# A change to a kernel

A Trainium2 kernel in raw Bass. Each change is traced through the code before it is run; then its result is given, and at the end why.

## The inputs

From the reference program:

~~~python
D_MODEL = 1024
BATCH = 1
SEQ = 256
DEPTH = 2
HEAD_DIM = 64
BRANCH_WIDTH = 256
N_BRANCH = 4
SB_HEADS = 4
Q_BLOCK = 128
S5_GROUPS = 16
S5_GROUP_CH = 16
S5_STATE = 64
S5_WIDTH = S5_GROUPS * S5_GROUP_CH
GLA_HEADS = 4
GLA_DK = 32
GLA_DV = 64
GLA_GATE_RANK = 16
GLA_GATE_NORM = 16.0
GLA_CHUNK = 64
DSA_HEADS = 4
DSA_PATTERNS = ((128, 1), (512, 4), (2048, 16))
DSA_BLOCK = 128
ROPE_THETA = 10000.0
D_FF = 2816
RMS_EPS = 1e-6
IN_SPLITS = (
    3 * SB_HEADS * HEAD_DIM,
    S5_WIDTH,
    GLA_HEADS * GLA_DK,
    GLA_HEADS * GLA_DK,
    GLA_HEADS * GLA_DV,
    GLA_HEADS * GLA_DV,
    GLA_GATE_RANK,
    3 * DSA_HEADS * HEAD_DIM,
    N_BRANCH * D_MODEL,
)
IN_WIDTH = sum(IN_SPLITS)
kernel_name = "hybrid_gated_four_mixer_macaron"
~~~

The reference program's inputs, by name, type and shape:

~~~text
x: float32 [1, 256, 1024]
ffn1_norm: float32 [2, 1024]
ffn1_w_in: float32 [2, 1024, 5632]
ffn1_w_out: float32 [2, 2816, 1024]
mix_norm: float32 [2, 1024]
w_in: float32 [2, 1024, 6672]
s5_lam_re: float32 [2, 16, 64]
s5_lam_im: float32 [2, 16, 64]
s5_log_step: float32 [2, 16]
s5_b_re: float32 [2, 16, 64, 16]
s5_b_im: float32 [2, 16, 64, 16]
s5_c_re: float32 [2, 16, 16, 64]
s5_c_im: float32 [2, 16, 16, 64]
s5_d: float32 [2, 16, 16]
s5_w_glu: float32 [2, 256, 512]
gla_w_gate: float32 [2, 16, 128]
gla_b_gate: float32 [2, 128]
gla_norm: float32 [2, 256]
dsa_q_norm: float32 [2, 64]
dsa_k_norm: float32 [2, 64]
w_branch: float32 [2, 4, 256, 1024]
w_out: float32 [2, 1024, 1024]
ffn2_norm: float32 [2, 1024]
ffn2_w_in: float32 [2, 1024, 5632]
ffn2_w_out: float32 [2, 2816, 1024]
~~~

## The kernel

This version passes the check below. Parts that the changes do not touch are left out, as marked.

~~~python
import math
from contextlib import ExitStack
import numpy as np
import concourse.bass as bass
from concourse import mybir
F32 = mybir.dt.float32
F32R = mybir.dt.float32r
ACT = mybir.ActivationFunctionType
ALU = mybir.AluOpType
AX = mybir.AxisListType
P = 128
LAYERS = 2
T = 256
D = 1024
KT = D // P
# ... lines 16 to 18 left out
HEADS = 4
EPS = 1e-6
BLK = 2048
HALF = BLK // 2
QUARTER = BLK // 4
RING = 3
FFN_BLOCKS = FT + FT // 2
SEQ = ["s5u", "sbq", "sbk", "gqk", "dq", "dk", (0, 1), "sbv", "gv", (0, 0), "dv", "gr", (1, 0), (1, 1),
       (0, 2), (0, 3), (1, 2), (1, 3), (2, 0), (2, 1), (2, 2), (2, 3),
       (3, 0), "out0", (3, 1), "out1", (3, 2), "out2", (3, 3), "out3"]
NSEQ = len(SEQ)
# ... lines 30 to 32 left out
PER_LAYER = 2 * FFN_BLOCKS + MIX_BLOCKS
assert PER_LAYER % RING == 0 and FFN_BLOCKS % RING == 0 and MIX_BLOCKS % RING == 0
NATURAL = {"dq", "dk", "sbv", "dv", "gv"}
SLOT = {name: m for m, name in enumerate(SEQ)}
GATES = [x for x in SEQ if isinstance(x, tuple)]
NGATE = len(GATES)
def is_gate(m):
    return isinstance(SEQ[m], tuple)
def is_branch(m):
    return m in (SLOT["out0"], SLOT["out1"], SLOT["out2"], SLOT["out3"])
# ... lines 43 to 48 stand in the diff
def bank_of(m):
    return EVACUATED.index(m) % 2
# ... lines 51 to 63 stand in the diff
ATT = T + P
# ... lines 65 to 68 left out
ST = STATES // P
# ... lines 70 to 88 left out
class PER:
    w_hi = 2 * PER_LAYER
    w_lo = 2 * PER_LAYER
# ... lines 92 to 107 left out
    evac_v = len(EVACUATED) - len(NATURAL)
# ... lines 109 to 113 left out
    s5_tab = 1
    s5_r = 1
    s5_rden = 1
    s5_coef = 1
# ... lines 118 to 120 left out
    s5_scan = ST // 2
    s5_state = ST
# ... lines 123 to 125 left out
    s5_gelu = 1
# ... lines 127 to 136 stand in the diff
    gg = 1
    gg_evac = 1
    gla_z = 1
    gla_ln = 1
    gla_zread = 1
    gla_mid = 1
# ... lines 143 to 149 stand in the diff
    gla_ss = 1
# ... lines 151 to 159 left out
    dsa_s = HEADS
    dsa_max = 2
    dsa_r = 2
    rope_tab = 1
# ... lines 164 to 170 stand in the diff
    b_lo = 4
    pb_half = 4
    gated = 8
# ... lines 174 to 181 stand in the diff
TWO_PI = 2 * math.pi
# ... lines 183 to 187 left out
class Steps:
    def __init__(self, eng, sem, layer, per):
        self.eng, self.sem, self.layer, self.per, self.n = eng, sem, layer, per, 0
    def mark(self, ins):
        ins.then_inc(self.sem, 1)
        self.n += 1
        return self.n
    def wait(self, n):
        self.eng.wait_ge(self.sem, self.layer * self.per + n)
    def link(self, ins):
        self.wait(self.mark(ins))
def build(nc, x_in, stream, params_in, const_in, out):
    ctx = ExitStack()
    with ctx:
        def sb(name, shape, dt=F32):
            return ctx.enter_context(nc.sbuf_tensor(name, shape, dt))
        def sem(name):
            return ctx.enter_context(nc.semaphore(name))
        raw = sb("raw", [P, RING, BLK])
        w_hi = sb("w_hi_t", [P, RING, BLK], F32R)
        w_lo = sb("w_lo_t", [P, RING, BLK], F32R)
# ... lines 209 to 211 left out
        G = sb("G", [P, 4, KT, T])
# ... lines 213 to 218 left out
        attA = sb("attA", [P, HEADS, ATT])
        attB = sb("attB", [P, HEADS, ATT])
# ... lines 221 to 238 left out
        gq = attB[:, :, :].rearrange("p h c -> p (h c)")[:, 4 * T:5 * T]
# ... lines 240 to 254 left out
        mix_hi = [(h_hi if dt < 2 else u_hi)[:, dt, :] for dt in range(KT)]
# ... lines 256 to 262 stand in the diff
        ropeX = yb[:, :, :, :].rearrange("p a b t -> p (a b t)").rearrange("p (t h d) -> p t h d", t=2, h=8)
# ... lines 264 to 269 left out
        banks = ctx.enter_context(nc.psum_tensor("banks", [P, 8, 512], F32))
# ... lines 271 to 273 left out
        s.w_lo = sem("w_lo")
# ... lines 275 to 304 left out
        s.evac_v = sem("evac_v")
# ... lines 306 to 310 left out
        s.s5_tab = sem("s5_tab")
        s.s5_r = sem("s5_r")
        s.s5_rden = sem("s5_rden")
        s.s5_coef = sem("s5_coef")
# ... lines 315 to 317 left out
        s.s5_scan = sem("s5_scan")
        s.s5_state = sem("s5_state")
# ... lines 320 to 325 left out
        s.sb_z = sem("sb_z")
        s.sb_ln = sem("sb_ln")
        s.sb_sp = sem("sb_sp")
        s.sb_acc = sem("sb_acc")
        s.sb_exp = sem("sb_exp")
        s.sb_w = sem("sb_w")
# ... lines 332 to 335 left out
        s.gla_z = sem("gla_z")
        s.gla_ln = sem("gla_ln")
        s.gla_zread = sem("gla_zread")
# ... lines 339 to 342 left out
        s.gla_attm = sem("gla_attm")
# ... lines 344 to 360 left out
        s.dsa_exp = sem("dsa_exp")
# ... lines 362 to 367 stand in the diff
        s.b_lo = sem("b_lo")
# ... lines 369 to 383 left out
        def c(name, rows=P):
            a, n = CONST[name]
            return cst[0:rows, a:a + n]
        def p_(name):
            a, n = PARAM[name]
            return prm[:, a:a + n]
        eps_c, half_pi_c, one_c = (c("scalars")[:, i:i + 1] for i in range(3))
        block = ctx.enter_context(nc.Block())
        @block.sync
        def _(sp):
# ... lines 394 to 412 left out
            for n in range(2):
                sp.wait_ge(s.w_lo, 2 * RING + 2 + 2 * n)
                load(RING + n, n)
            sp.dma_start(prm[:, NGAIN:NPARAM], params_in[0][:, NGAIN:NPARAM]).then_inc(s_params, 16)
            sp.wait_ge(s.w_lo, 2 * RING + 6)
            load(RING + 2, 2)
            sp.dma_start(cst[:, NFIRST:NCONST], const_in[:, NFIRST:NCONST]).then_inc(s_rest, 16)
            for layer in range(LAYERS):
                def next_three(n0):
                    for slot in range(RING):
                        sp.wait_ge(s.w_lo, layer * PER.w_lo + 2 * n0 + 2 * slot + 2)
# ... lines 424 to 440 left out
        def _(pe):
# ... lines 442 to 452 left out
            def single(o, st, mv, start=True, stop=True):
                return pe.matmul(o, st, mv, start=start, stop=stop, skip_group_check=True)
# ... lines 455 to 457 left out
            for layer in range(LAYERS):
                def block_ready(b):
                    pe.wait_ge(s.w_lo, layer * PER.w_lo + 2 * b + 8)
                def in_part(b, slot, bank, where, kts, tiles=2):
                    for kt in kts:
                        for ct in range(tiles):
                            last = kt == KT - 1 and ct == tiles - 1
                            three(banks[:, bank, ct * T:(ct + 1) * T], w(slot, kt * 256 + ct * P, P),
                                  act_tiles(kt, where=where), kt == 0 and ct == 0, last, s.w_used if last else None)
                def in_block(b, slot, bank, where=0, tiles=2):
                    block_ready(b)
                    in_part(b, slot, bank, where, range(KT), tiles)
# ... lines 470 to 489 left out
                def very_first_three(bank):
# ... lines 491 to 497 left out
                    for j in range(3):
                        for q in (2, 3):
# ... lines 500 to 502 left out
                            else:
                                pe.wait_ge(s.w_lo, 2 * RING + 2 * j + 2)
# ... lines 505 to 519 left out
                def sum_squares(norm):
# ... lines 521 to 523 left out
                    if 3 * layer + norm in BY_ROW:
                        single(banks[:, 3, 0:T], c("neg_ones"), squares[0][:, 0, :]).then_inc(s.ss, 1)
# ... lines 526 to 539 left out
                def ffn(f, b0):
# ... lines 541 to 553 left out
                        very_first_three(4)
# ... lines 555 to 561 stand in the diff
                        pe.wait_ge(s.h_ab, layer * PER.h_ab + FT * f + 2 * i - 1)
                        wide_block(b0 + 3 * i - 1, (b0 + 2) % 3, 4, f)
                        out_block(i - 1, b0 + 3 * i, b0 % 3, False)
# ... lines 565 to 572 left out
                def mixer():
                    b0 = FFN_BLOCKS
# ... lines 575 to 585 left out
                    def s5_in(pairs):
                        pair = pairs[0]
                        if pair == 0:
# ... lines 589 to 598 stand in the diff
                                a = PARAM["s5_b"][0] + (part * 2 + i // 4) * P
                                bank = (4 if i // 2 == 1 else 6) + i % 2
                                ins = single(banks[:, bank, part * T:(part + 1) * T], prm[q:q + 32, a:a + P],
                                             s5u[q:q + 32, i // 4, :], part == 0, True)
                        ins.then_inc(s.s5_p, 1)
# ... lines 604 to 610 stand in the diff
                                q = 32 * (i % 4)
                                o = banks[q:q + 32, 3, half * T:(half + 1) * T]
                                ins = single(o, s5c[:, part, i, :], st_of[i // 2][:, i % 2, part, :],
                                             part == 0 and half == 0, part == 1)
                        ins.then_inc(s.s5_y, 1)
                    def sb_scores():
                        pe.wait_ge(s.evac_v, layer * PER.evac_v + NTH[SLOT["sbk"]])
                        pe.wait_ge(s.s5_rot, layer * PER.s5_rot + 2)
                        pe.wait_ge(s.gg_evac, layer * PER.gg_evac + 1)
# ... lines 620 to 626 stand in the diff
                        single(banks[:, bank, T:ATT], c("neg_suffix"), attA[:, h, T:ATT], False, True) \
# ... lines 628 to 634 stand in the diff
                            for jt in range(1 if i < 4 else 2):
                                col = GC * i if jt == 0 else T + GC * i - P
                                for h in range(HEADS):
# ... lines 638 to 641 left out
                    def dsa_scores():
# ... lines 643 to 645 left out
                        for h in range(HEADS):
                            bank = banks[:, DSA_BANK[h], :]
                            single(bank[:, 0:P], hd(dqT, h, 0, P), hd(dkT, h, 0, P))
                            single(bank[:, P:ATT], hd(dqT, h, P, P), hd(dkT, h, 0, T), False).then_inc(s.dsa_s, 1)
                    def dsa_turn(h):
# ... lines 651 to 654 left out
                        ins.then_inc(s.dsa_pt, 1)
                    def gate_channels():
                        pe.wait_ge(s.gg_w, layer * PER.gg_w + 1)
                        for half in range(2):
                            for j in range(4):
                                kt = 4 * half + j
                                a = PARAM["w_gg"][0] + 16 * kt
                                ins = single(banks[32 * j:32 * j + 32, 2, T:2 * T], prm[:, a:a + 32], hT[:, kt, :],
                                             half == 0, half == 1)
                        ins.then_inc(s.gg, 1)
                    def pieces(m):
                        if m == 1:
# ... lines 667 to 677 stand in the diff
                            pe.wait_ge(s.evac_a, layer * PER.evac_a + NTH[SLOT["sbv"]])
# ... lines 679 to 685 stand in the diff
                        if m == 14:
                            pe.wait_ge(s.gla_sq, layer * PER.gla_sq + 1)
                            single(banks[:, 4, :], c("head_ones"), gn[:, 1, :]).then_inc(s.gla_ss, 1)
                            pe.wait_ge(s.dsa_rope, layer * PER.dsa_rope + 1)
                            pe.wait_ge(s.s5_rot, layer * PER.s5_rot + ST // 2)
                            for side in range(2):
                                for pair in range(2):
                                    for tt in range(2):
                                        ins = pe.transpose(
                                            banks[:, 6 + side, pair * T + tt * P:pair * T + (tt + 1) * P],
                                            dqk[:, tt, 4 * side + 2 * pair:4 * side + 2 * pair + 2, :]
                                            .rearrange("p h d -> p (h d)"), c("ident"))
# ... lines 698 to 709 stand in the diff
                            pe.wait_ge(s.gla_v, layer * PER.gla_v + 1)
# ... lines 711 to 737 left out
                    for m in range(NSEQ):
# ... lines 739 to 745 left out
                        if m >= 2:
                            prev = EVACUATED[EVACUATED.index(m) - 2]
                            if BY_ACT[prev]:
                                pe.wait_ge(s.evac_a, layer * PER.evac_a + NTH[prev])
                            else:
                                pe.wait_ge(s.evac_v, layer * PER.evac_v + NTH[prev])
# ... lines 752 to 767 left out
                    pe.wait_ge(s.evac_v, layer * PER.evac_v + PER.evac_v)
# ... lines 769 to 787 left out
        def _(act):
# ... lines 789 to 849 left out
            for layer in range(LAYERS):
# ... lines 851 to 859 left out
                def hidden_hi(f, j, buf, k=None, slot=None, hi=h_hi):
# ... lines 861 to 863 left out
                    act.activation(hi[:, buf, :], hf[:, buf, :], ACT.Copy).then_inc(s.h_hi, 1)
                def first_root(n):
# ... lines 866 to 868 left out
                    act.activation(U[:, 5, :], U[:, 5, :], ACT.Exp, scale=-0.5).then_inc(s.y0_row, 1)
                def ffn(f):
# ... lines 871 to 890 left out
                    if f == 0:
                        act.wait_ge(s_params, (layer + 1) * 16)
                        act.activation(s5n[:, 0, :], p_("log_step"), ACT.Exp).then_inc(s.s5_exp, 1)
# ... lines 894 to 904 left out
                    if f == 0:
# ... lines 906 to 910 left out
                        act.activation(s5n[:, 2, :], s5n[:, 1, :], ACT.Exp).then_inc(s.s5_r, 1)
# ... lines 912 to 935 left out
# ... lines 936 to 955 stand in the diff
                def evacuate(m):
                    bank = banks[:, bank_of(m), :]
                    name = SEQ[m]
                    act.wait_ge(s.w_used, layer * PER.w_used + FFN_BLOCKS + m + 1 + RING)
                    act.wait_ge(s.rstd, BY_COLUMN.index(3 * layer + 1) + 1)
                    for tt in range(2):
# ... lines 962 to 966 left out
                        ins = act.activation(dst, bank[:, tt * BW:(tt + 1) * BW], ACT.Copy,
# ... lines 968 to 986 stand in the diff
                            act.activation(kd[:, at:at + n], gB[:, 0, 0:n], ACT.Exp, scale=-1.0 / 16,
                                           bias=gmid[:, 0, i:i + 1])
# ... lines 989 to 995 stand in the diff
                        act.wait_ge(s.dsa_ms, layer * PER.dsa_ms + 1)
                        own.link(act.activation(dms[:, 2, :], dms[:, 1, :], ACT.Ln))
                        act.activation(dms[:, 2, :], dms[:, 2, :], ACT.Exp, scale=-0.5).then_inc(s.dsa_y0, 1)
# ... lines 999 to 1001 left out
                    if m == 13:
                        act.wait_ge(s.gla_o, layer * PER.gla_o + 1)
                        act.activation(gn[:, 0, :], banks[:, 2, :], ACT.Copy).then_inc(s.gla_oc, 1)
                        act.activation(gn[:, 1, :], banks[:, 2, :], ACT.Square).then_inc(s.gla_sq, 1)
                        act.wait_ge(s.evac_v, layer * PER.evac_v + NTH[SLOT["gr"]])
                        act.activation(gn[:, 2, :], gr[:, :, :].rearrange("p a t -> p (a t)"), ACT.Tanh, scale=0.5) \
                            .then_inc(s.gla_tanh, 1)
                    if m == 14:
                        act.wait_ge(s.dsa_t, layer * PER.dsa_t + 1)
                        act.activation(dqT, banks[:, 6, :], ACT.Copy, scale=0.125).then_inc(s.dsa_qk, 1)
                        act.activation(dkT, banks[:, 7, :], ACT.Copy).then_inc(s.dsa_qk, 1)
# ... lines 1013 to 1021 left out
                    if m == 15:
# ... lines 1023 to 1033 stand in the diff
                    if m == 20:
# ... lines 1035 to 1037 left out
                        act.activation(s5g[:, 1, :], banks[:, 5, :], ACT.Tanh, scale=0.25).then_inc(s.s5_sig, 1)
# ... lines 1039 to 1042 left out
                def dilated_weights(h0):
                    act.wait_ge(s.dsa_r, layer * PER.dsa_r + h0 // 2 + 1)
# ... lines 1045 to 1048 left out
                def mixed_hi(dt):
                    act.wait_ge(s.mixed, layer * PER.mixed + dt + 1)
                    if dt == 2:
                        act.wait_ge(s.w_used, layer * PER.w_used + FFN_BLOCKS + SLOT[LAST_OF_U] + 1 + RING)
                    act.activation(mix_hi[dt], U[:, dt, :], ACT.Copy, scale=0.5).then_inc(s.m_hi, 1)
                def mixer():
                    k0 = FFN_BLOCKS // RING
                    for m in range(NSEQ):
                        if BY_ACT[m]:
                            evacuate(m)
                        if is_branch(m):
# ... lines 1060 to 1064 left out
                                mixed_hi(dt)
# ... lines 1066 to 1075 stand in the diff
                    for o in range(len(OUT_TILES) - 1):
                        m = NSEQ + o
# ... lines 1078 to 1089 left out
        def _(dve):
            dve.sem_inc(s.w_lo, 2 * RING)
            def half_rest(layer, k, slot, half):
                a = half * HALF
                dve.wait_ge(s.w_hi, layer * PER.w_hi + 2 * (k * RING + slot) + half + 1)
                dve.tensor_tensor(w_lo[:, slot, a:a + HALF], raw[:, slot, a:a + HALF],
                                  w_hi[:, slot, a:a + HALF].bitcast(F32), ALU.subtract) \
                    .then_inc(s.w_lo, 2 if one_tile(k, slot) else 1)
            def rest_of_weights(layer, k, slot):
                half_rest(layer, k, slot, 0)
                if not one_tile(k, slot):
                    half_rest(layer, k, slot, 1)
            def split_pair(stage, name, q, where=0):
                dve.wait_ge(s.u_hi, 4 * stage + q + 1)
                for kt in (2 * q, 2 * q + 1):
                    ins = dve.scalar_tensor_tensor(out=in_lo[where][:, kt, :], in0=hT[:, kt, :],
# ... lines 1106 to 1109 left out
            def add_squares(done):
# ... lines 1111 to 1121 left out
                one = squares[0][:, 0, :]
                dve.tensor_tensor(one, one, squares[0][:, 1, :], ALU.add).then_inc(s.sq_sum, 1)
            dve.wait_ge(s_gain, 16)
            def first_u(n):
# ... lines 1126 to 1128 left out
                for kt in range(a, b):
                    if kt >= 2 and kt % 2 == 0:
                        dve.wait_ge(s.u_hi, kt // 2 + 1)
                    ins = dve.scalar_tensor_tensor(out=u_lo[:, kt, :], in0=hT[:, kt, :],
# ... lines 1133 to 1169 left out
            for layer in range(LAYERS):
# ... lines 1171 to 1219 left out
                def scale(f, j, buf, k, slot, bank=None):
# ... lines 1221 to 1242 left out
                def ffn(f):
# ... lines 1244 to 1292 left out
                    def residual(q):
                        if q < 3:
                            dve.wait_ge(s.ffn_acc, layer * PER.ffn_acc + 3 * f + q + 1)
                        else:
                            dve.wait_ge(s.w_used, layer * PER.w_used + RING * (k0 + FT // 2 - 1) + 2 + 1 + RING)
                        dve.scalar_tensor_tensor(out=hT[:, 2 * q:2 * q + 2, :].rearrange("p a t -> p (a t)"),
                                                 in0=banks[:, q, :], scalar=0.5,
                                                 in1=hT[:, 2 * q:2 * q + 2, :].rearrange("p a t -> p (a t)"),
                                                 op0=ALU.mult, op1=ALU.add).then_inc(s.res, 1)
# ... lines 1302 to 1304 left out
                    if last:
                        for q in range(4):
                            residual(q)
                        return
                    rest_of_weights(layer, k0 + i + 1, 0)
# ... lines 1310 to 1324 stand in the diff
                    dve.wait_ge(s.s5_p, layer * PER.s5_p + max(1, pair))
# ... lines 1326 to 1332 stand in the diff
                    wide = lambda r: r[:, i:i + 2, :].unsqueeze(2).to_broadcast([P, 2, 2, T])
                    dve.tensor_tensor(x[:, :, 0, :, :], bank, wide(rotC), ALU.mult)
                    dve.tensor_tensor(x[:, :, 1, :, :], bank, wide(rotS), ALU.mult).then_inc(s.s5_rot, 1)
                def s5_add(pair):
                    dve.wait_ge(s.s5_rot, layer * PER.s5_rot + pair + 1)
                    x = s5x_of[pair]
                    re, im = x[:, :, 0, 0, :], x[:, :, 0, 1, :]
                    dve.tensor_tensor(re, re, x[:, :, 1, 1, :], ALU.add)
                    dve.tensor_tensor(im, im, x[:, :, 1, 0, :], ALU.subtract).then_inc(s.s5_x, 1)
                def s5_scan(pair):
                    dve.wait_ge(s.s5_x, layer * PER.s5_x + pair + 1)
                    x = s5x_of[pair]
                    for i in (2 * pair, 2 * pair + 1):
                        decay = s5n[:, 2, i:i + 1].to_broadcast([P, T])
                        for part in range(2):
                            ins = dve.tensor_tensor_scan(x[:, i % 2, 1, part, :], decay, x[:, i % 2, 0, part, :],
                                                         0.0, ALU.mult, ALU.add)
                    ins.then_inc(s.s5_scan, 1)
# ... lines 1351 to 1355 left out
                def dilated_softmax(h):
                    two = slice(h, h + 2)
# ... lines 1358 to 1365 left out
                def dilated_factors(h):
                    two = slice(h, h + 2)
# ... lines 1368 to 1407 stand in the diff
                        own.link(dve.tensor_tensor_scan(gB[:, 0, :], one_c.to_broadcast([P, T]), gB[:, 1, :], 0.0,
                                                        ALU.mult, ALU.add))
# ... lines 1410 to 1415 stand in the diff
                        far = kd[:, 4 * P:6 * T].rearrange("p (i t) -> p i t", i=4)
                        k = gqk[:, 1, :].unsqueeze(1).to_broadcast([P, 4, T])
                        dve.scalar_tensor_tensor(out=near, in0=near, scalar=GLA_MOST, in1=k[:, :, 0:P],
                                                 op0=ALU.min, op1=ALU.mult)
                        own.link(dve.tensor_scalar(gq[:, :], gq[:, :], GLA_MOST, float(32 ** -0.5), ALU.min, ALU.mult))
                        dve.tensor_tensor(gq[:, :], gq[:, :], gqk[:, 0, :], ALU.mult).then_inc(s.gla_kq, 1)
                        dve.scalar_tensor_tensor(out=far, in0=far, scalar=GLA_MOST, in1=k, op0=ALU.min, op1=ALU.mult) \
# ... lines 1423 to 1430 stand in the diff
                        flat = dqk[:, :, :, :].rearrange("p t h d -> p (t h) d")
                        own.link(dve.tensor_tensor(flat, flat, dms[:, 4, :].unsqueeze(2).to_broadcast([P, 16, 64]),
                                                   ALU.mult))
                    if m == 12:
# ... lines 1435 to 1443 left out
                        own.wait(n)
# ... lines 1445 to 1447 left out
                        own.wait(n)
# ... lines 1449 to 1462 left out
                    if m == 18:
# ... lines 1464 to 1468 left out
                        own.wait(n)
# ... lines 1470 to 1484 left out
                    if m == 19:
# ... lines 1486 to 1490 left out
                        for k in range(2):
                            ins = dve.scalar_tensor_tensor(
# ... lines 1493 to 1499 left out
                    if m == 1:
                        s5_times(0), s5_times(1)
                    if m == 2:
# ... lines 1503 to 1513 stand in the diff
                        dve.wait_ge(s.pb_half, layer * PER.pb_half + q + 1)
                        dve.wait_ge(s.tanh, layer * PER.tanh + TANH_OF[q])
                    else:
                        dve.wait_ge(s.w_used, layer * PER.w_used + FFN_BLOCKS + SLOT[f"out{q}"] + 1 + RING)
# ... lines 1518 to 1529 left out
                def evacuate(m):
# ... lines 1531 to 1533 left out
                    if is_gate(m):
                        q, branch = SEQ[m]
                        if branch >= 2:
                            dve.wait_ge(s.s5_state, layer * PER.s5_state + 2 * q + 2)
# ... lines 1538 to 1541 left out
                    dve.scalar_tensor_tensor(out=dst, in0=bank, scalar=factor,
                                             in1=rstd_row[:, :].unsqueeze(1).to_broadcast([P, n, T]),
                                             op0=ALU.mult, op1=ALU.mult).then_inc(s.evac_v, 1)
                def mixer():
                    k0 = FFN_BLOCKS // RING
                    dve.wait_ge(s_rest, 16)
                    for m in range(NSEQ):
# ... lines 1549 to 1559 left out
                        if SEQ[m] == (0, 0):
                            dve.wait_ge(s.s5_state, layer * PER.s5_state + 4)
                        if not BY_ACT[m]:
# ... lines 1563 to 1568 stand in the diff
                            mixed_lo(1)
# ... lines 1570 to 1572 left out
                    for o, tiles in enumerate(OUT_TILES):
# ... lines 1574 to 1582 left out
                        if tiles[-1] % 2 == 1:
                            split_pair(layer * 3 + 2, "g_ffn2", q, where=1)
                    add_squares(layer * 3 + 2)
# ... lines 1586 to 1594 stand in the diff
                ffn(0)
# ... lines 1596 to 1603 left out
        def _(pool):
            pool.memset(attB[:, 0, 0:T], 0.0).then_inc(s.warm, 1)
            pool.wait_ge(s_const, 16)
            for layer in range(LAYERS):
# ... lines 1608 to 1613 left out
                one, zero, minus_half, three_halves = (const(i) for i in (2, 3, 4, 5))
# ... lines 1615 to 1625 left out
                def rotations():
# ... lines 1627 to 1633 left out
                    while w < T:
                        n = min(ST, T // w)
                        for a in range(0, ST, n):
# ... lines 1637 to 1647 left out
                            if 2 * w == T and a + n == ST:
                                pool.tensor_tensor(rotS[new], ta, tb, ALU.add).then_inc(s.s5_tab, 1)
# ... lines 1650 to 1741 left out
    put("strict", np.tile(r[:, None] < r[None, :], (1, 2)))
# ... lines 1743 to 1750 left out
    both = lambda a, b: np.concatenate([a, b], 1).reshape(2, P, 64).transpose(1, 0, 2)
# ... lines 1752 to 1769 left out
    for layer in range(LAYERS):
# ... lines 1771 to 1792 left out
def _params(i):
    k = np.zeros((LAYERS + 1, P, NPARAM), np.float32)
    for layer in range(LAYERS):
# ... lines 1796 to 1803 left out
        put("b_gate", tiles(i["gla_b_gate"][layer]))
# ... lines 1805 to 1809 left out
        gate = np.zeros((4, 32, P), np.float32)
# ... lines 1811 to 1842 left out
~~~

## The check

Each version is built for the chip and then run in the instruction-level simulator with its race detector on. The run must end, and the outputs must be finite and agree with the reference within bounds. A version can fail by a data race, a semaphore race, a deadlock, NaN or inf, wrong values, a read of memory that it has not written, or a refusal by the build. The simulator fills memory that was never written with NaN and refuses most reads of bytes that still belong to an earlier tile. The race detector takes semaphore waits and drains, with what follows from them, as order. Queue order serves between TensorE's matmuls and transposes, except in the row-tile case below; on another engine it does not order a compute instruction's write after an earlier compute instruction's read, whatever the distance. It also counts as data races, when nothing orders them, two engines on one PSUM bank and 32-partition quadrant, reads included; two matmuls from different row tiles of one tiling mode into one bank and quadrant; and two Pool instructions in which different Q7 cores both read or both write the same 16 partitions, the cores being counted from each operand's start partition. A wait on an engine's compute instruction covers its earlier compute instructions. Most reads of SBUF or PSUM bytes last written under another tensor's name are refused, padding included.

## Change 1, to the kernel above

~~~diff
--- before.py
+++ after.py
@@ -43,6 +43,11 @@
 BY_ACT = [SEQ[m] in NATURAL for m in range(NSEQ)]
 NTH = [sum(BY_ACT[i] == BY_ACT[m] and not is_branch(i) for i in range(m + 1)) for m in range(NSEQ)]
 EVACUATED = [m for m in range(NSEQ) if not is_branch(m)]
+TANH_AT = {m: [SEQ[m]] for m in range(NSEQ) if is_gate(m)}
+for later, earlier in [(12, (6, 9)), (17, (15, 16))]:
+    TANH_AT[later] = [SEQ[m] for m in earlier] + TANH_AT[later]
+    for m in earlier:
+        del TANH_AT[m]
 TANH_OF = [1 + max(GATES.index((q, n)) for n in range(4)) for q in range(4)]
 def norm_bank(norm):
     return 7 if norm == 1 else 3
@@ -51,13 +56,13 @@
 SB_BANK = (4, 5, 2, 3)
 DSA_BANK = (6, 7, 4, 5)
 STRAIGHT = [(j, q) for j in range(2) for q in range(4)]
-SS_AFTER, ROW_AFTER = (4, 3, 4), 5
+SS_AFTER, ROW_AFTER = (4, 4, 4), 6
 BY_ROW = [n for n in range(3 * LAYERS) if n % 3 != 1 and n > 0]
 BY_COLUMN = [n for n in range(3 * LAYERS) if n not in BY_ROW]
 SQ_ADDS = [sum(3 if i in BY_ROW else 2 for i in range(n)) for n in range(3 * LAYERS)]
 FIRST_U = [(0, 1), (1, 2), (2, 4), (4, 8)]
 FIRST_W = [(0, 0, 1), (0, 1, 2), (1, 0, 2), (2, 0, 2), (0, 2, 4), (1, 2, 4), (2, 2, 4)]
-S5_IN = {1: (0, 1), 7: (2,), 13: (3,)}
+S5_IN = {1: (0, 1), 3: (2,), 13: (3,)}
 S5_OUT = {11: 0, 18: 1}
 LAST_OF_U = (3, 3)
 MIXED_AT = [((0,), (1,)), ((), ()), ((), ()), ((2, 3, 4, 5), (6, 7))]
@@ -127,10 +132,10 @@
     s5_glu = 1
     s5_sig = 1
     sb_z = HEADS
-    sb_ln = HEADS
-    sb_sp = HEADS
+    sb_ln = 2
+    sb_sp = 2
     sb_acc = HEADS
-    sb_exp = HEADS
+    sb_exp = 2
     sb_w = HEADS
     sb_o = 1
     gg_w = 1
@@ -143,7 +148,7 @@
     gla_exp = 1
     gla_kq = 2
     gla_att = 1
-    gla_attm = HEADS
+    gla_attm = 2
     gla_o = 1
     gla_oc = 1
     gla_sq = 1
@@ -164,7 +169,8 @@
     dsa_exp = HEADS
     dsa_p = HEADS
     dsa_pt = HEADS
-    dsa_pte = HEADS
+    dsa_pte = 2
+    dsa_pte_v = 2
     dsa_o = 1
     y = 2
     b_hi = 4
@@ -174,8 +180,8 @@
     mixed = 8
     m_hi = 8
     m_lo = 8
-    dve = 40
-    act = 13
+    dve = 38
+    act = 9
     pool = 236
 class Signals:
     pass
@@ -256,7 +262,6 @@
         mix_lo = [(h_lo if dt < 2 else u_lo)[:, dt, :] for dt in range(KT)]
         sbq, sbk = sbqk[:, 0, :, :], sbqk[:, 1, :, :]
         gv, gr = sbqk[:, 0, :, :], sbqk[:, 1, :, :]
-        sbt = G[:, 1, 4:7, :].rearrange("p a t -> p (a t)").rearrange("p (h c) -> p h c", h=2)
         gB = U[:, 6:8, :]
         kd = U[:, 0:6, :].rearrange("p a t -> p (a t)")
         gn = U[:, :, :].rearrange("p (k a) t -> p k (a t)", k=4)
@@ -362,6 +367,7 @@
         s.dsa_p = sem("dsa_p")
         s.dsa_pt = sem("dsa_pt")
         s.dsa_pte = sem("dsa_pte")
+        s.dsa_pte_v = sem("dsa_pte_v")
         s.dsa_o = sem("dsa_o")
         s.y = sem("y")
         s.b_hi = sem("b_hi")
@@ -555,7 +561,12 @@
                     else:
                         first_two(b0, 4, 2 * f, f)
                         in_block(b0 + 2, (b0 + 2) % 3, 6, where=f)
-                    in_block(b0 + 3, b0 % 3, 7, where=f)
+                    if layer == 0 and f == 0:
+                        for half in range(2):
+                            pe.wait_ge(s.w_lo, 4 * RING + half + 1)
+                            in_part(3, 0, 7, 0, range(4 * half, 4 * half + 4))
+                    else:
+                        in_block(b0 + 3, b0 % 3, 7, where=f)
                     pe.wait_ge(s.row_read, layer * PER.row_read + 2 * f + 1)
                     out_block(0, b0 + 4, (b0 + 1) % 3, False)
                     with pe.Fori(2, FT // 2 - 1) as i:
@@ -589,10 +600,8 @@
                             pe.wait_ge(s.evac_v, layer * PER.evac_v + NTH[SLOT["s5u"]])
                         else:
                             pe.wait_ge(s.s5_rot, layer * PER.s5_rot + pair)
-                        if pair == 2:
-                            pe.wait_ge(s.gla_zread, layer * PER.gla_zread + 1)
                         if pair == 3:
-                            pe.wait_ge(s.gla_attm, layer * PER.gla_attm + HEADS)
+                            pe.wait_ge(s.gla_attm, layer * PER.gla_attm + 2)
                         for part in range(2):
                             for i in range(2 * pair, 2 * pair + 2 * len(pairs)):
                                 q = 32 * (i % 4)
@@ -604,7 +613,7 @@
                     def s5_out(half):
                         pe.wait_ge(s.s5_state, layer * PER.s5_state + 4 * half + 4)
                         if half == 0:
-                            pe.wait_ge(s.sb_exp, layer * PER.sb_exp + HEADS)
+                            pe.wait_ge(s.sb_exp, layer * PER.sb_exp + 2)
                             pe.wait_ge(s.s5_coef, layer * PER.s5_coef + 1)
                         for part in range(2):
                             for i in range(4 * half, 4 * half + 4):
@@ -620,7 +629,7 @@
                         for h in range(HEADS):
                             scores(SB_BANK[h], sbk, sbq, h).then_inc(s.sb_z, 1)
                     def sb_suffix(h):
-                        pe.wait_ge(s.sb_sp, layer * PER.sb_sp + h + 1)
+                        pe.wait_ge(s.sb_sp, layer * PER.sb_sp + h // 2 + 1)
                         bank = SB_BANK[h]
                         single(banks[:, bank, 0:T], c("neg_suffix"), attA[:, h, 0:T], False, False)
                         single(banks[:, bank, P:T], c("neg_ones"), attA[:, h, T:ATT], False, False)
@@ -628,7 +637,7 @@
                             .then_inc(s.sb_acc, 1)
                     def gla_scores():
                         pe.wait_ge(s.gla_kq, layer * PER.gla_kq + 2)
-                        pe.wait_ge(s.sb_exp, layer * PER.sb_exp + HEADS)
+                        pe.wait_ge(s.sb_exp, layer * PER.sb_exp + 2)
                         pe.wait_ge(s.s5_rot, layer * PER.s5_rot + 3)
                         for i in range(NGC):
                             at = P * i if i < 4 else P * 4 + T * (i - 4)
@@ -667,11 +676,12 @@
                             gate_channels()
                         if m == 3:
                             sb_scores()
-                            single(banks[:, 7, 0:T], p_("w_gate"), gq[:, :]).then_inc(s.gla_z, 1)
+                            for tt in range(2):
+                                ins = single(banks[:, 2 + tt, ATT:512], p_("w_gate"), gq[:, tt * P:(tt + 1) * P], False)
+                            ins.then_inc(s.gla_z, 1)
                         if m == 7:
-                            sb_suffix(0), sb_suffix(1)
-                        if m == 9:
-                            sb_suffix(2), sb_suffix(3)
+                            for h in range(HEADS):
+                                sb_suffix(h)
                         if m == 11:
                             pe.wait_ge(s.gla_zread, layer * PER.gla_zread + 1)
                             pe.wait_ge(s.sb_w, layer * PER.sb_w + HEADS)
@@ -679,7 +689,7 @@
                             attend(2, sbv, attA).then_inc(s.sb_o, 1)
                             gla_scores()
                         if m == 13:
-                            pe.wait_ge(s.gla_attm, layer * PER.gla_attm + HEADS)
+                            pe.wait_ge(s.gla_attm, layer * PER.gla_attm + 2)
                             pe.wait_ge(s.evac_a, layer * PER.evac_a + NTH[SLOT["gv"]])
                             pe.wait_ge(s.b_lo, layer * PER.b_lo + 1)
                             attend(2, gv, attA).then_inc(s.gla_o, 1)
@@ -698,12 +708,13 @@
                             ins.then_inc(s.dsa_t, 1)
                         if m == 15:
                             dsa_scores()
-                        if m == 18:
+                        if m == 19:
                             for h in range(HEADS):
                                 dsa_turn(h)
                         if m == 20:
                             pe.wait_ge(s.s5_inner, layer * PER.s5_inner + 1)
-                            pe.wait_ge(s.dsa_pte, layer * PER.dsa_pte + HEADS)
+                            pe.wait_ge(s.dsa_pte, layer * PER.dsa_pte + 2)
+                            pe.wait_ge(s.dsa_pte_v, layer * PER.dsa_pte_v + 2)
                             pe.wait_ge(s.evac_a, layer * PER.evac_a + NTH[SLOT["dv"]])
                             attend(3, dv, attB).then_inc(s.dsa_o, 1)
                             pe.wait_ge(s.s5_gelu, layer * PER.s5_gelu + 1)
@@ -936,20 +947,8 @@
                     square_pair(stage, 2)
                     square_pair(stage, 3)
                     round_weights(layer, k0 + i + 1, 2)
-                def softplus_parts(h0):
-                    for h in (h0, h0 + 1):
-                        act.wait_ge(s.sb_z, layer * PER.sb_z + h + 1)
-                        if h >= 2:
-                            act.wait_ge(s.sb_sp, layer * PER.sb_sp + h - 1)
-                    marks = [own.mark(act.activation(sbt[:, h % 2, :], banks[:, SB_BANK[h], 0:ATT], ACT.Abs))
-                             for h in (h0, h0 + 1)]
-                    for h in (h0, h0 + 1):
-                        own.wait(marks[h % 2])
-                        marks[h % 2] = own.mark(act.activation(sbt[:, h % 2, :], sbt[:, h % 2, :], ACT.Exp, scale=-1.0))
-                    for h in (h0, h0 + 1):
-                        own.wait(marks[h % 2])
-                        act.activation(sbt[:, h % 2, :], sbt[:, h % 2, :], ACT.Ln, bias=one_c) \
-                            .then_inc(s.sb_ln, 1)
+                def scored(h):
+                    return banks[:, SB_BANK[h]:SB_BANK[h] + 2, 0:ATT]
                 def branch_hi(n, y, scale):
                     act.activation(b_hi[:, n, :, :].rearrange("p a t -> p (a t)"), y, ACT.Copy, scale=scale) \
                         .then_inc(s.b_hi, 1)
@@ -968,19 +967,29 @@
                                              scale=rstd[:, tt:tt + 1])
                     ins.then_inc(s.evac_a, 1)
                 def pieces(m):
-                    if m in (4, 7):
-                        softplus_parts(0 if m == 4 else 2)
-                    if m in (7, 9):
-                        for h in (0, 1) if m == 7 else (2, 3):
-                            act.wait_ge(s.sb_acc, layer * PER.sb_acc + h + 1)
-                            act.activation(attA[:, h, :], banks[:, SB_BANK[h], 0:ATT], ACT.Exp) \
-                                .then_inc(s.sb_exp, 1)
                     if m == 3:
+                        act.wait_ge(s.sb_z, layer * PER.sb_z + HEADS)
+                        act.wait_ge(s.s5_tab, layer * PER.s5_tab + 1)
+                        act.wait_ge(s.s5_coef, layer * PER.s5_coef + 1)
+                        for h in (0, 2):
+                            own.mark(act.activation(attA[:, h:h + 2, :], scored(h), ACT.Abs))
                         act.wait_ge(s.gla_z, layer * PER.gla_z + 1)
-                        own.link(act.activation(gB[:, 0, :], banks[:, 7, 0:T], ACT.Abs, bias=p_("b_gate")))
-                        own.link(act.activation(gB[:, 0, :], gB[:, 0, :], ACT.Exp, scale=-1.0))
+                        gz = gB[:, 0, :].rearrange("p (c t) -> p c t", c=2)
+                        own.link(act.activation(gz, banks[:, 2:4, ATT:512], ACT.Abs, bias=p_("b_gate")))
+                        own.mark(act.activation(gB[:, 0, :], gB[:, 0, :], ACT.Exp, scale=-1.0))
+                        for h in (0, 2):
+                            n = own.mark(act.activation(attA[:, h:h + 2, :], attA[:, h:h + 2, :], ACT.Exp, scale=-1.0))
+                        own.wait(n)
+                    if m == 4:
                         act.activation(gB[:, 0, :], gB[:, 0, :], ACT.Ln, bias=one_c).then_inc(s.gla_ln, 1)
-                    if m == 5:
+                        for h in (0, 2):
+                            act.activation(attA[:, h:h + 2, :], attA[:, h:h + 2, :], ACT.Ln, bias=one_c) \
+                                .then_inc(s.sb_ln, 1)
+                    if m == 7:
+                        for h in (0, 2):
+                            act.wait_ge(s.sb_acc, layer * PER.sb_acc + h + 2)
+                            act.activation(attA[:, h:h + 2, :], scored(h), ACT.Exp).then_inc(s.sb_exp, 1)
+                    if m == 6:
                         act.wait_ge(s.gla_mid, layer * PER.gla_mid + 1)
                         for i in range(NGC):
                             at, n = (P * i, P) if i < 4 else (P * 4 + T * (i - 4), T)
@@ -989,7 +998,7 @@
                             ins = act.activation(gq[:, GC * i:GC * i + GC], gB[:, 0, GC * i:GC * i + GC], ACT.Exp,
                                                  scale=1.0 / 16, bias=gmid[:, 1, i:i + 1])
                         ins.then_inc(s.gla_exp, 1)
-                    if m == 6:
+                    if m == 5:
                         act.wait_ge(s.evac_a, layer * PER.evac_a + NTH[SLOT["dk"]])
                         act.activation(ropeX, dqk[:, :, :, :], ACT.Square).then_inc(s.dsa_sq, 1)
                     if m == 8:
@@ -1023,11 +1032,6 @@
                         act.wait_ge(s.gla_v, layer * PER.gla_v + 1)
                         own.link(act.activation(gn[:, 3, :], gn[:, 1, :], ACT.Ln))
                         act.activation(gn[:, 3, :], gn[:, 3, :], ACT.Exp, scale=-0.5).then_inc(s.gla_y0, 1)
-                    if m == 18:
-                        for h in range(HEADS):
-                            act.wait_ge(s.dsa_pt, layer * PER.dsa_pt + h + 1)
-                            act.activation(attB[:, h, :], banks[:, DSA_BANK[h], 0:ATT], ACT.Copy) \
-                                .then_inc(s.dsa_pte, 1)
                     if m == 19:
                         act.wait_ge(s.s5_inner, layer * PER.s5_inner + 1)
                         act.activation(s5g[:, 1, :], s5g[:, 1, :], ACT.Tanh).then_inc(s.s5_tanh, 1)
@@ -1066,10 +1070,15 @@
                             continue
                         if m == 17:
                             dilated_weights(2)
+                        if m == 19:
+                            for h in (0, 2):
+                                act.wait_ge(s.dsa_pt, layer * PER.dsa_pt + h + 1)
+                                act.activation(attB[:, h, :], banks[:, DSA_BANK[h], 0:ATT], ACT.Copy) \
+                                    .then_inc(s.dsa_pte, 1)
                         round_weights(layer, k0 + m // RING + 1, m % RING)
-                        if is_gate(m):
-                            q, n = SEQ[m]
-                            act.wait_ge(s.evac_v, layer * PER.evac_v + NTH[m])
+                        for gate in TANH_AT.get(m, ()):
+                            q, n = gate
+                            act.wait_ge(s.evac_v, layer * PER.evac_v + NTH[SLOT[gate]])
                             x = G[:, n, 2 * q:2 * q + 2, :]
                             act.activation(x, x, ACT.Tanh).then_inc(s.tanh, 1)
                         pieces(m)
@@ -1310,15 +1319,14 @@
                     if f == 1:
                         dve.wait_ge(s_params, (layer + 2) * 16)
                     residual(0)
-                    half_rest(layer, k0 + i + 1, 1, 0)
+                    residual(1)
                     split(0)
-                    residual(1)
-                    half_rest(layer, k0 + i + 1, 1, 1)
                     residual(2)
                     split(1)
                     residual(3)
                     split(2)
                     split(3)
+                    rest_of_weights(layer, k0 + i + 1, 1)
                     add_squares(layer * 3 + (1 if f == 0 else 3))
                     rest_of_weights(layer, k0 + i + 1, 2)
                 def s5_times(pair):
@@ -1326,7 +1334,7 @@
                     if pair == 0:
                         dve.wait_ge(s.s5_tab, layer * PER.s5_tab + 1)
                     if pair >= 2:
-                        dve.wait_ge(s.s5_state, layer * PER.s5_state + 2 * pair)
+                        dve.wait_ge(s.s5_state, layer * PER.s5_state + (2 if pair == 2 else 6))
                     i, x = 2 * pair, s5x_of[pair]
                     bank = banks[:, 4:6, :] if pair == 1 else banks[:, 6:8, :]
                     bank = bank.rearrange("p i (c t) -> p i c t", c=2)
@@ -1368,40 +1376,28 @@
                     dve.wait_ge(s.dsa_exp, layer * PER.dsa_exp + h + 2)
                     dve.reciprocal(dmx[:, two, 4:6], dmx[:, two, 2:4]).then_inc(s.dsa_r, 1)
                 def diagonal(x):
-                    return x.rearrange("p (c q) -> p c q", q=P)[:, 0:3:2, :]
+                    return x.rearrange("p h (c q) -> p h c q", q=P)[:, :, 0:3:2, :]
+                strict = c("strict").rearrange("p (c q) -> p c q", q=P).unsqueeze(1).to_broadcast([P, 2, 2, P])
                 def gla_mask(h):
                     dve.wait_ge(s.gla_att, layer * PER.gla_att + 1)
-                    dve.scalar_tensor_tensor(out=attA[:, h, :], in0=banks[:, 4 + h, 0:ATT], scalar=3e38,
-                                             in1=c("causal"), op0=ALU.min, op1=ALU.mult).then_inc(s.gla_attm, 1)
+                    causal = c("causal").unsqueeze(1).to_broadcast([P, 2, ATT])
+                    dve.scalar_tensor_tensor(out=attA[:, h:h + 2, :], in0=banks[:, 4 + h:6 + h, 0:ATT], scalar=3e38,
+                                             in1=causal, op0=ALU.min, op1=ALU.mult).then_inc(s.gla_attm, 1)
                 def pieces(m):
                     if m == 1:
                         dve.wait_ge(s.gg, layer * PER.gg + 1)
                         dve.wait_ge(s.s5_tab, layer * PER.s5_tab + 1)
                         dve.tensor_tensor(gq[:, :], banks[:, 2, T:2 * T], rstd_row[:, :], ALU.mult) \
                             .then_inc(s.gg_evac, 1)
-                    if m in (5, 8):
-                        for h in (0, 1) if m == 5 else (2, 3):
-                            dve.wait_ge(s.sb_ln, layer * PER.sb_ln + h + 1)
-                            own.link(dve.scalar_tensor_tensor(out=attA[:, h, :], in0=banks[:, SB_BANK[h], 0:ATT],
-                                                              scalar=0.0, in1=sbt[:, h % 2, :], op0=ALU.max,
-                                                              op1=ALU.add))
-                            dve.tensor_tensor(diagonal(attA[:, h, :]), diagonal(attA[:, h, :]), c("strict").rearrange("p (c q) -> p c q", q=P),
-                                              ALU.mult).then_inc(s.sb_sp, 1)
-                    if m in (8, 10):
-                        for h in (0, 1) if m == 8 else (2, 3):
-                            dve.wait_ge(s.sb_exp, layer * PER.sb_exp + h + 1)
-                            dve.scalar_tensor_tensor(out=diagonal(attA[:, h, :]), in0=diagonal(attA[:, h, :]),
-                                                     scalar=3e38, in1=c("strict").rearrange("p (c q) -> p c q", q=P), op0=ALU.min,
-                                                     op1=ALU.mult).then_inc(s.sb_w, 1)
                     if m == 7:
                         dve.wait_ge(s.dsa_sq, layer * PER.dsa_sq + 1)
                         own.link(dve.tensor_reduce(dms[:, 0, :], ropeX.rearrange("p t h d -> p (t h) d"),
                                                    AX.X, ALU.add))
                         dve.tensor_scalar(dms[:, 1, :], dms[:, 0, :], 1.0 / 64, EPS, ALU.mult, ALU.add) \
                             .then_inc(s.dsa_ms, 1)
-                    if m == 4:
+                    if m == 5:
                         dve.wait_ge(s.gla_ln, layer * PER.gla_ln + 1)
-                        dve.tensor_scalar(gB[:, 1, :], banks[:, 7, 0:T], p_("b_gate"), 0.0, ALU.add, ALU.min) \
+                        dve.tensor_scalar(gB[:, 1, :].rearrange("p (c t) -> p c t", c=2), banks[:, 2:4, ATT:512], p_("b_gate"), 0.0, ALU.add, ALU.min) \
                             .then_inc(s.gla_zread, 1)
                         dve.wait_ge(s.gla_zread, layer * PER.gla_zread + 1)
                         own.link(dve.tensor_tensor(gB[:, 1, :], gB[:, 1, :], gB[:, 0, :], ALU.subtract))
@@ -1410,6 +1406,19 @@
                         mid = gB[:, 0, :].rearrange("p (i t) -> p i t", i=NGC)[:, :, GC // 2 - 1]
                         dve.tensor_scalar(gmid[:, 0, :], mid, 1.0 / 16, None, ALU.mult)
                         dve.tensor_scalar(gmid[:, 1, :], mid, -1.0 / 16, None, ALU.mult).then_inc(s.gla_mid, 1)
+                    if m in (5, 6):
+                        h = 0 if m == 5 else 2
+                        two = attA[:, h:h + 2, :]
+                        dve.wait_ge(s.sb_ln, layer * PER.sb_ln + m - 4)
+                        own.link(dve.scalar_tensor_tensor(out=two, in0=banks[:, SB_BANK[h]:SB_BANK[h] + 2, 0:ATT],
+                                                          scalar=0.0, in1=two, op0=ALU.max, op1=ALU.add))
+                        dve.tensor_tensor(diagonal(two), diagonal(two), strict, ALU.mult).then_inc(s.sb_sp, 1)
+                    if m == 10:
+                        for h in range(HEADS):
+                            one = attA[:, h, :].rearrange("p (c q) -> p c q", q=P)[:, 0:3:2, :]
+                            dve.wait_ge(s.sb_exp, layer * PER.sb_exp + h // 2 + 1)
+                            dve.scalar_tensor_tensor(out=one, in0=one, scalar=3e38, in1=strict[:, 0, :, :],
+                                                     op0=ALU.min, op1=ALU.mult).then_inc(s.sb_w, 1)
                     if m == 9:
                         dve.wait_ge(s.gla_exp, layer * PER.gla_exp + 1)
                         near = kd[:, 0:4 * P].rearrange("p (i t) -> p i t", i=4)
@@ -1423,8 +1432,7 @@
                             .then_inc(s.gla_kq, 1)
                     if m == 11:
                         dve.wait_ge(s.sb_o, layer * PER.sb_o + 1)
-                        for h in range(HEADS):
-                            gla_mask(h)
+                        gla_mask(0), gla_mask(2)
                         branch_lo(0, 0, banks[:, 2, :], 1.0)
                         dve.wait_ge(s.dsa_y0, layer * PER.dsa_y0 + 1)
                         newton(dms[:, 1, :], dms[:, 2, :], dms[:, 3, :], dms[:, 4, :])
@@ -1503,11 +1511,14 @@
                         s5_add(0), s5_add(1)
                     if m == 3:
                         s5_scan(0), s5_scan(1)
-                    if m in (8, 13):
-                        pair = 2 if m == 8 else 3
-                        s5_times(pair), s5_add(pair)
-                    if m in (9, 14):
-                        s5_scan(2 if m == 9 else 3)
+                    if m == 7:
+                        s5_times(2)
+                    if m == 8:
+                        s5_add(2), s5_scan(2)
+                    if m == 13:
+                        s5_times(3), s5_add(3)
+                    if m == 14:
+                        s5_scan(3)
                 def gate(dt):
                     q = dt // 2
                     if dt % 2 == 0:
@@ -1563,6 +1574,10 @@
                             evacuate(m)
                         if m == 17:
                             dilated_factors(2)
+                        if m == 19:
+                            for h in (1, 3):
+                                dve.wait_ge(s.dsa_pt, layer * PER.dsa_pt + h + 1)
+                                dve.tensor_copy(attB[:, h, :], banks[:, DSA_BANK[h], 0:ATT]).then_inc(s.dsa_pte_v, 1)
                         rest_of_weights(layer, k0 + m // RING + 1, m % RING)
                         if m == SLOT["out0"] + 1:
                             mixed_lo(0)
@@ -1586,9 +1601,8 @@
                     rest_of_weights(layer, (FFN_BLOCKS + MIX_BLOCKS) // RING, 2)
                 if layer == 0:
                     norm_sum(0)
-                    half_rest(0, 1, 0, 0)
                     norm_root(0)
-                    half_rest(0, 1, 0, 1)
+                    rest_of_weights(0, 1, 0)
                     norm_copy(0)
                 else:
                     norm_row(0)
~~~

### Trace

**1. Hunks in order.**
- `TANH_AT`: gate tanh of m=6, 9 moves to 12; of 15, 16 to 17.
- `SS_AFTER`, `ROW_AFTER` retuned; `S5_IN` pair 2 moves from m=7 to m=3.
- `PER`: `sb_ln`, `sb_sp`, `sb_exp`, `gla_attm`, `dsa_pte` become 2; new `dsa_pte_v`; `dve` 38, `act` 9.
- `sbt` removed.
- PE `ffn`: first block 3 taken in halves on `w_lo`.
- PE `s5_in`: `gla_zread` wait dropped; waits rescaled in `s5_out`, `sb_suffix`, `gla_scores`, m=13, m=20.
- PE m=3: gate matmul goes to `banks[:, 2 + tt, ATT:512]` with start False; all suffixes at m=7; `dsa_turn` at m=19.
- ACT: softplus in place in `attA`, two heads at once; pieces 5 and 6 swap; `dsa_pte` copies for heads 0, 2 at m=19.
- DVE: `ffn` tail reordered; `s5_times(2)` waits `s5_state` 2; paired masks; `attB` copies for heads 1, 3; prologue reordered.

**2. Own-step counts.** ACT loses `softplus_parts`: 4 marks per call, 2 calls, 8. The old m=3 had 2 links; the new m=3 has 2+1+1+2 = 6. So 13 − 8 − 2 + 6 = 9, as `PER.act` says. DVE: four softplus links become two, 40 − 2 = 38. The other counts: `sb_ln` 2, `sb_sp` 2, `sb_exp` 2, `sb_w` 4, `gla_attm` 2, `dsa_pte` 2 and `dsa_pte_v` 2. All agree.

**3. Tanh order.** Increments run (0,1), (0,0), (1,0) at m=12, (1,1) at 13, (0,2) at 14, then (0,3), (1,2), (1,3) at 17. That is the order of `GATES`, so `TANH_OF` still counts rightly. Each tanh waits `evac_v` for its own slot.

**4. First block 3.** `w_lo` starts at 2·RING = 6, and blocks 0 to 2 bring it to 12. The halves of block 3 give 13 and 14, the values `4 * RING + half + 1`. Half 0 reads kt 0 to 3, columns 0 to 1023 = `HALF`. Only kt 0, ct 0 starts, and `w_used` rises once at kt 7.

**5. Gate matmul without start.** `SB_BANK` = (4, 5, 2, 3), and `sb_scores` precedes the gate matmul on TensorE. The Trainium skill, PSUM — Partial Sum Buffer, states that a starting matmul clears the written-bits over its whole bank on the quadrants it writes, and that a later non-starting matmul overwrites where the bit is clear. The body of `scores` is left out. The suffix accumulates on 0:ATT = 0:384 only, and if the scores start their bank and write no other columns, the bits of columns 384:512 stay clear until the gate matmul, which overwrites them. It also leaves the score bits set for `sb_suffix`. The stale `gg` values in bank 2, columns 256:512, were read before `gg_evac`, which `sb_scores` waits for.

**6. Banks 2 and 3 between PE and ACT at m=3.** ACT waits `sb_z` ≥ 4, then runs `for h in (0, 2): own.mark(act.activation(attA[:, h:h + 2, :], scored(h), ACT.Abs))`. For h=2, `scored(2)` is `banks[:, 2:4, 0:384]`, all 128 partitions. Only after both activations does ACT run `act.wait_ge(s.gla_z, ...)`. On PE the fourth `sb_z` increment is attached to the head 3 scores. The two gate matmuls come after it and write bank 2 and bank 3, columns 384:512, with no wait on ACT. Does any earlier ACT wait cover them?
- `s5_tab` comes from Pool's `rotations`, and `s5_coef` from the S5 coefficient chain. Neither follows PE's m=3.
- ACT's m=3 (`sbk` is index 2, `gqk` index 3) is not in `NATURAL`, so ACT does no `evacuate` there.
- `round_weights(layer, k0 + m // RING + 1, m % RING)` precedes `pieces(m)` on ACT. At m=3 it fills slot 0 with block 6, and slot 0 holds block 3, so a printed `w_used` pattern would place this step after PE has consumed block 3. Its body and the position of PE's `pieces(m)` within the loop are both left out.

The evacuation lines narrow this down. `sb_scores` waits for the evacuation of `sbk` (m=2). It runs at PE m=3, either before block 3 or after it. If the pieces precede the block, a `w_used` wait for block 3 covers the gate matmuls. If they follow it, which hides the evacuation latency, the wait covers nothing. ACT's explicit `sb_z` wait at m=3 and `gla_z` wait in the old code do not decide between the two.

On the printed lines, the read of banks 2 and 3 is ordered only after the scores. The same skill page says that a PE write and a ScalarE read on one bank and quadrant collide even on disjoint columns, and the detector counts this as a race. The suspicion stays open.

**7. DVE against ACT on banks 2 and 3.** DVE m=5 reads `banks[:, 2:4, ATT:512]` after `gla_ln`, which ACT raises at m=4, after both Abs reads. The later PE suffix for heads 2 and 3 waits `sb_sp` 2, raised at DVE m=6, after the DVE reads. ACT's Exp at m=7 waits `sb_acc` h+2: 2 covers banks 4 and 5, and 4 covers banks 2 and 3. Heads 0 and 1 are read while PE writes other banks. This is ordered.

**8. `attA` in place.** `own.link` on the `gz` Abs covers both head Abs before the Exp. `own.wait(n)` covers all three Exp before the Ln at m=4. DVE max-and-add waits `sb_ln` 1, then 2, and links before the diagonal mask. The `s5_tab` and `s5_coef` waits guard earlier scratch use of `attA`, whose lines are left out. The m=7 Exp overwrites `attA` after `sb_acc`, which ends PE's reads of those heads.

**9. S5 pair 2.** PE writes banks 6 and 7 after `s5_rot` 2, raised at DVE m=1. Bank 7 no longer holds the gate logits, so the dropped `gla_zread` wait goes with them. `s5_times(2)` at m=7 waits `s5_p` 2 and `s5_state` 2, where it used to wait 4. DVE first waits `s5_state` 4 at (0,0), m=9. `s5x_of` is left out; if pair 2 reuses pair 0's buffer, 2 states suffice. `s5_add` and `s5_scan` keep their semaphore waits.

**10. GLA mask and DSA copies.** `gla_mask(0)` reads banks 4:6 and `gla_mask(2)` banks 6:8, after `gla_att` and `sb_o`, with one PSUM input each. At m=19 ACT reads banks 6 and 4, DVE banks 7 and 5, each after its own `dsa_pt` count, so no bank is shared. PE m=20 waits for both semaphores. The `attB` copies follow PE's turn of that head. The DVE copies stand before `rest_of_weights` at m=19. PE's m=19 block needs weights from DVE m=16, so no cycle shows.

**11. Swapped ACT pieces.** `gla_mid` is raised at DVE m=5 and awaited at ACT m=6. `dsa_sq` is raised at ACT m=5, after the `dk` evacuation. DVE's pieces at m=5 need ACT m=4 only. Block 8 needs DVE m=5 weights, which come before the pieces. The graph is acyclic as printed.

**12. FFN tail.** `split(0)` now follows `residual(1)` rather than a weight half; its waits are left out. The `w_lo` order is unchanged. The values of `SS_AFTER` and `ROW_AFTER` are used only in lines left out.

**13. Weighing.** The counts, tanh order and accumulation bits agree. The one access that no printed line closes is ACT's Abs over `scored(2)`, reading banks 2 and 3 before the `gla_z` wait while TensorE writes columns 384:512 of those banks. It could be closed only by an unseen wait in `round_weights`. The forecast is a PSUM bank race at mixer step 3 of layer 0.

Verdict before the run: it fails with a data race (chance of passing: 42 in 100).

### Result

The version failed with a data race.

~~~text
PsumBankConflict: PSUM bank conflict (core 0): Activation READ(banks) and the earlier PE WRITE(banks) both use PSUM bank 2, partitions 0-31, and nothing orders them: the earlier instruction is PE instruction #1531 and engine Activation is only synchronized with PE instructions through #1530.
Prior Instruction I-1112 :  PE Matmult out=[dt.float32@banks_set+1408:[[4096, 128], [1, 128]]] in=[dt.float32@attB_set+1024:[[1536, 128], [1, 128]], dt.float32@prm_set+181:[[2501, 128], [1, 128]]] start_tensor_calc=False stop_tensor_calc=True tile_size=(128, 128) tile_position=(0, 0) 
Current Instruction I-6841 : ACT Activation out=[dt.float32@attA_set+768:[[1536, 128], [1, 768]]] in=[dt.float32@banks_set+1024:[[4096, 128], [512, 2], [1, 384]], 0, 1, 0] func=ActivationFunctionType.Abs  update:S[act]++1
~~~

## Trying a fix

Step 6 found this fault. PE #1531 is the first gate matmul, writing bank 2 from column 384 (1408 = 2 * 512 + 384); the Activation Abs over `scored(2)` is synchronized only through #1530, the last score counted by `sb_z`. The Abs has to wait for `gla_z`, which also covers the bank 3 matmul.

~~~diff
--- before.py
+++ after.py
@@ -972,7 +972,7 @@
                         act.wait_ge(s.s5_tab, layer * PER.s5_tab + 1)
                         act.wait_ge(s.s5_coef, layer * PER.s5_coef + 1)
+                        act.wait_ge(s.gla_z, layer * PER.gla_z + 1)
                         for h in (0, 2):
                             own.mark(act.activation(attA[:, h:h + 2, :], scored(h), ACT.Abs))
-                        act.wait_ge(s.gla_z, layer * PER.gla_z + 1)
                         gz = gB[:, 0, :].rearrange("p (c t) -> p c t", c=2)
                         own.link(act.activation(gz, banks[:, 2:4, ATT:512], ACT.Abs, bias=p_("b_gate")))
~~~

`gla_z` rises on the second gate matmul, so both PE writes to banks 2 and 3 precede every ACT read there. The matmuls wait on nothing that ACT does after this point, so no cycle arises, and the own-step count stays 9. The remaining risk is a fault hidden so far: buffer reuse in `s5x_of`, scratch lifetimes around `attA`, or the left-out uses of `SS_AFTER` and `ROW_AFTER`. A pass is more likely than not. Chance of passing: 77 in 100.

The patched version passed the check.

The pass confirms that waiting for `gla_z` before the Abs reads orders banks 2 and 3; the patched version was not run on a chip. The patch cures the fault but adds more order than needed: the Abs over `scored(0)` reads banks 4 and 5, which the gate matmuls do not write, and gives up its possible overlap with them. Moving the wait between the two Abs would keep it.

## Why change 1 failed

The columns are disjoint, but the rule goes by bank and 32-partition quadrant, as the check's text and the Trainium skill, PSUM — Partial Sum Buffer, both state. Before the change the gate matmul wrote bank 7, outside `SB_BANK`, and ScalarE read it after its semaphore.

A chip could be harmed too (not run), if the read and the matmul overlap in time: the skill page then reports `PSUM_COLLISION` and mostly wrong data for a colliding reader, disjoint columns included.

The trace in hindsight. The forecast was right, and step 6 decided it. The result settles that step's open doubt: no wait in the left-out `round_weights` covered the gate matmuls. Steps 5 (`scores`), 8 (scratch use of `attA`), 9 (`s5x_of`) and 12 (`split`, `SS_AFTER`, `ROW_AFTER`) rested on left-out lines. The patched version keeps those changes and passed the simulator check, which settles nothing about the chip.

To carry over. When a matmul output is moved into spare columns of a PSUM bank that another engine reads or writes, check that each such access to that bank, on any columns, in a 32-partition quadrant that the matmul writes, is ordered before or after the matmul.
